# A change to a kernel

A Trainium2 kernel in raw Bass. Each change is traced through the code before it is run; then its result is given, and at the end why.

## The inputs

From the reference program:

~~~python
D_MODEL = 1024
BATCH = 1
SEQ = 512
DEPTH = 1
D_MIX = D_MODEL
HEAD_DIM = 64
GDN_HEADS = (D_MIX // 2) // HEAD_DIM
GDN_WIDTH = GDN_HEADS * HEAD_DIM
CONV_K = 4
CHUNK = 64
SWA_Q_HEADS = (D_MIX // 2) // HEAD_DIM
SWA_KV_HEADS = 2
SWA_GROUP = SWA_Q_HEADS // SWA_KV_HEADS
SWA_Q_WIDTH = SWA_Q_HEADS * HEAD_DIM
SWA_KV_WIDTH = SWA_KV_HEADS * HEAD_DIM
WINDOW = 128
BLOCK = 128
ROPE_THETA = 10000.0
N_GROUPS = 4
EXPERTS_PER_GROUP = 8
N_EXPERTS = N_GROUPS * EXPERTS_PER_GROUP
TOP_K = 2
D_EXPERT = D_MODEL // 4
EPS = 1e-6
IN_WIDTHS = (GDN_WIDTH, GDN_WIDTH, GDN_WIDTH, GDN_WIDTH, GDN_HEADS, GDN_HEADS,
             SWA_Q_WIDTH, SWA_KV_WIDTH, SWA_KV_WIDTH)
IN_WIDTH = sum(IN_WIDTHS)
MIX_OUT_WIDTH = GDN_WIDTH + SWA_Q_WIDTH
CTX_LEN = 256
GRID_W = 64
MIX_W = 2 * D_MODEL
SSD_HEADDIM = 64
SSD_W = 3 * MIX_W // 4
SSD_HEADS = SSD_W // SSD_HEADDIM
SSD_GROUPS = 4
SSD_HPG = SSD_HEADS // SSD_GROUPS
SSD_STATE = 128
SSD_CONV = 5
SSD_CHUNK = 128
N_EXPERTS_2 = 32
def setup_inputs(seed=0):
    out = dict(first_inputs(seed))
    for name, value in second_inputs(seed + 1).items():
        if name != "x":
            out[name + "_2"] = value
    return out
def setup_inputs(seed=0):
    import zlib
    import numpy as np
    out = dict(_drawn_inputs(seed))
    spreads = {}
    factors = {'b_ada': 3.31,
     'q_norm': 4.955,
     'k_norm': 5.755,
     'sinks': 64.0,
     'b_group': 8.0,
     'b_router': 7.848,
     'ctx_2': 6.586,
     'c_ctx_2': 5.926,
     'b_mod_2': 3.155,
     'norm1_w_2': 4.957,
     'norm2_w_2': 10.822,
     'conv_b_2': 25.744,
     'd_skip_2': 200.0,
     'ssd_norm_w_2': 17.064,
     'pool_scale_2': 3.242,
     'router_b_2': 16.623,
     'b1_2': 25.157,
     'b2_2': 64.0,
     'final_norm_w_2': 23.489}
    for name, (base, spread) in spreads.items():
        noise = np.random.default_rng([zlib.crc32(name.encode()), seed]).standard_normal(out[name].shape)
        drawn = base * np.exp(spread * noise) if base else spread * noise
        out[name] = jnp.asarray(drawn.astype(out[name].dtype))
    for name, factor in factors.items():
        out[name] = (out[name] * factor).astype(out[name].dtype)
    return out
~~~

## The kernel

This version passes the check below. Parts that the changes do not touch are left out, as marked.

~~~python
from contextlib import ExitStack
import numpy as np
import concourse.bass as bass
from concourse import mybir
F32 = mybir.dt.float32
I32 = mybir.dt.int32
ACT = mybir.ActivationFunctionType
ALU = mybir.AluOpType
AX = mybir.AxisListType
P = 128
D = 1024
T = 512
CTX = 256
KT = D // P
NT = T // P
NC_ = CTX // P
EPS = 1e-6
HD = 64
# ... lines 19 to 23 left out
SSD_W = 1536
SSD_H = 24
SSD_G = 4
HPG = SSD_H // SSD_G
ST = 128
XT = SSD_W // P
CONV_T = (SSD_W + 2 * SSD_G * ST) // P
DT_C = 2 * SSD_H
# ... lines 32 to 35 left out
E = 32
# ... lines 37 to 39 left out
TOP2 = 4
LIMIT = 7.0
ALPHA = 1.702
BIG = 1e30
# ... lines 44 to 49 left out
PARAMS = 5
# ... lines 51 to 55 left out
    at, out = 0, {}
# ... lines 57 to 65 left out
        self.fixed, self.kinds, self.order, self.most = fixed, kinds, order, most
# ... lines 67 to 71 left out
        for kind in kinds:
# ... lines 73 to 111 left out
        rank = self.order[b]
# ... lines 113 to 126 left out
        for rank, kind in enumerate(self.kinds):
# ... lines 128 to 163 left out
        at, w = CONST[name]
# ... lines 165 to 192 left out
        for row in range(P // GRID):
# ... lines 194 to 224 left out
        self.row = self.sb("row", [P, ROW_W])
        self.xT = self.sb("xT", [P, KT, T])
        self.hT = self.sb("hT", [P, KT, T])
# ... lines 228 to 234 left out
        self.rn = self.sb("rn", [P, T])
        self.gain = self.sb("gain", [P, 5, KT])
        self.ps = [ctx.enter_context(nc.psum_tensor(f"bank{i}", [P, 512], F32)) for i in range(8)]
# ... lines 238 to 240 left out
        self.zero = self.rn[:, 0:ZERO_W]
# ... lines 242 to 248 left out
    def sb(self, name, shape, dt=F32):
        return self.ctx.enter_context(self.nc.sbuf_tensor(name, shape, dt))
# ... lines 251 to 259 left out
        hT = self.hT[:].rearrange("p k n -> p (k n)")
        parts = [ring[:, i * SEAT:(i + 1) * SEAT] for i in range(8)] + [spare[:, i, :] for i in range(6)]
        return parts + [hT[:, i * SEAT:(i + 1) * SEAT] for i in range(2)]
    def c(self, name, lo=0, hi=None):
        at, w = CONST[name]
        return self.cst[:, at + lo:at + (w if hi is None else hi)]
    def v(self, name, lo=0, hi=None):
        at, w = VEC[name]
        return self.vec[:, at + lo:at + (w if hi is None else hi)]
    def r(self, name, lo=0, hi=None):
        at, w = ROW[name]
        return self.row[:, at + lo:at + (w if hi is None else hi)]
    def plan(self, pieces, slots):
        for src, slot in zip(pieces, slots):
# ... lines 274 to 291 left out
            self.nc.tensor.matmul(self.ps[bank][:, :], self.c("ident"), self.cst[:, 0:512], start=True, stop=True)
    def piece_done(self, i, bank=7):
        one = self.c("one")
        self.nc.tensor.matmul(self.ps[bank][0:1, 511:512], one, one, start=True, stop=True).then_inc(self.used[self.slot[i]], 1)
def bc(ap, n):
    return ap.unsqueeze(2).to_broadcast([ap.shape[0], ap.shape[1], n])
def bm(ap, n):
    return ap.unsqueeze(1).to_broadcast([ap.shape[0], n, ap.shape[1]])
# ... lines 300 to 304 left out
    for kk in range(k0, k1):
# ... lines 306 to 316 left out
        sb = lambda n, s: mem.enter_context(nc.sbuf_tensor(n, s, F32))
        wide = sb("m_wide", [P, KT, 32])
        row = sb("m_row", [P, 2, 512])
# ... lines 320 to 349 left out
                        last = nc.tensor.matmul(k.ps[2][:, i:i + 1], row[:, j % 2, (i % 4) * P:(i % 4 + 1) * P], k.c("one"), start=True, stop=True)
# ... lines 351 to 421 left out
    units = [("conv", m) for m in range(8)] + [("sq", m) for m in range(4)] + [("sk", g) for g in range(SKV)] + \
# ... lines 423 to 430 left out
    tiles = [(t["qkv"][:, m, :], HD ** -0.5 if m < 4 else 1.0) for m in range(8)] + \
# ... lines 432 to 443 left out
        sb = lambda n, s, d=F32: mem.enter_context(nc.sbuf_tensor(f"p1_{n}", s, d))
# ... lines 445 to 486 left out
                    nc.tensor.matmul(k.ps[5 - q][:, :], k.c("ident"), bm(k.c("causal"), 4), start=False, stop=True).then_inc(s["arg"], 1)
# ... lines 488 to 533 left out
                            last = nc.tensor.matmul(k.ps[4][:, c:c + 1], acc[:, j % 2, i * P:(i + 1) * P], k.c("one"), start=True, stop=True)
# ... lines 535 to 550 left out
                        dve.tensor_copy(k.mark[:], k.c("one")).then_inc(k.used[k.slot[at["aux"][j]]], 1)
# ... lines 552 to 607 left out
                    dve.scalar_tensor_tensor(k.hT[:, kk, :], k.xT[:, kk, :], k.gain[:, 0, kk:kk + 1], k.rn[:], ALU.mult, ALU.mult).then_inc(s["scaled"], 1)
# ... lines 609 to 718 left out
def gdn_prepare_phase(k, t):
# ... lines 720 to 724 left out
    with ExitStack() as mem:
        sb = lambda n, s: mem.enter_context(nc.sbuf_tensor(n, s, F32))
# ... lines 727 to 739 left out
        with nc.Block() as block:
# ... lines 741 to 838 left out
                def widen(p, blocks):
                    for w in range(2):
                        to = S(p, w).rearrange("p h (b n) -> p h b n", n=SUB)
                        block_of = k.c("blocks").unsqueeze(1).unsqueeze(3).to_broadcast([P, 4, 8, SUB])
                        dve.tensor_tensor(to, blocks[:, 4 * w:4 * w + 4, :].unsqueeze(2).to_broadcast([P, 4, 8, SUB]), block_of, ALU.mult).then_inc(s["inv"], 1)
# ... lines 844 to 861 left out
            def _(pe):
# ... lines 863 to 872 left out
                    nc.tensor.matmul(k.ps[6][:, :], k.c("ident"), bm(k.c("causal"), 4), start=False, stop=True).then_inc(s["arg"], 1)
# ... lines 874 to 891 left out
                            last = nc.tensor.transpose(k.ps[3 * w + 1][:, h * P:(h + 1) * P], S(p, w)[:, h, :], k.c("ident"))
# ... lines 893 to 940 left out
                flat = t["g"][:].rearrange("p c h -> p (c h)")
# ... lines 942 to 978 left out
        sb = lambda n, s: mem.enter_context(nc.sbuf_tensor(n, s, F32))
# ... lines 980 to 1068 left out
                        last = nc.tensor.transpose(k.ps[5][:, m * P:(m + 1) * P], out[:, c % 2, m * P:(m + 1) * P], k.c("ident"))
# ... lines 1070 to 1114 left out
    units = [(n, hp) for n in range(NT) for hp in range(4)]
    with ExitStack() as mem:
        sb = lambda n, s: mem.enter_context(nc.sbuf_tensor(n, s, F32))
# ... lines 1118 to 1166 left out
                        last = nc.tensor.transpose(k.ps[7][:, m * P:(m + 1) * P], out[:, n % 2, m * P:(m + 1) * P], k.c("ident"))
# ... lines 1168 to 1262 left out
                        last = nc.tensor.matmul(k.ps[4][:, c:c + 1], acc[:, j % 2, i * P:(i + 1) * P], k.c("one"), start=True, stop=True)
# ... lines 1264 to 1325 left out
                        dve.tensor_copy(k.mark[:], k.c("one")).then_inc(k.used[k.slot[mod + u]], 1)
# ... lines 1327 to 1345 left out
def router_phase(k, name, t, w_src, n_logits, top, b_row, hier, stage, plan, gain, shift, seats, up, down, seat_in):
    nc = k.nc
    with ExitStack() as mem:
        sb = lambda n, s, d=F32: mem.enter_context(nc.sbuf_tensor(f"{name}_{n}", s, d))
        wr = sb("wr", [P, KT, n_logits])
        htok = sb("htok", [P, NT, D])
        lg, lm, eq, key = sb("lg", [P, NT, n_logits]), sb("lm", [P, NT, E]), sb("eq", [P, NT, E]), sb("key", [P, NT, E])
        oh = sb("oh", [P, top, NT, E])
        asg, pre = sb("asg", [P, NT, E]), sb("pre", [P, NT, E])
        m, mk = sb("m", [P, top, NT]), sb("mk", [P, NT])
        gl, gm, geq, gk, pg = sb("gl", [P, NT, 4]), sb("gm", [P, NT]), sb("geq", [P, NT, 4]), sb("gk", [P, NT]), sb("pg", [P, NT])
        cnt, over, blk = sb("cnt", [P, E]), sb("over", [P, E]), sb("blk", [P, 8, E])
        num, tot, jump = sb("num", [P, E]), sb("tot", [P, E]), sb("jump", [P, E])
        order, mine, beats, chosen = sb("order", [E, E]), sb("mine", [E, 1]), sb("beats", [E, E]), sb("chosen", [E, PARAMS, E])
        prm, turns = sb("prm", [P, PARAMS, E]), sb("turns", [P, 1])
        far = sb("far", [P, 2, NT, E])
        pos, picked, sl = sb("pos", [P, NT, E]), sb("picked", [P, top, NT, E]), sb("sl", [P, top, NT])
        NA, J = top * NT, plan.splits
        OWN = NA * 3 // 4
        ek, code = sb("ek", [P, top, NT]), sb("code", [P, top, NT])
        whose, what = sb("whose", [P, J]), sb("what", [P, J])
# ... lines 1367 to 1374 stand in the diff
        def place_token(eng, a):
            return eng.tensor_scalar(put[:, a, :], k.c("slot", 0, QUARTER), flat(rest)[:, a:a + 1], flat(code)[:, a:a + 1], ALU.is_equal, ALU.mult)
        with nc.Block() as block:
            @block.sync
            def _(sp):
                sp.dma_start(wr[:], w_src).then_inc(s["w"], 16)
                for i, (kind, b, j) in enumerate(plan.ring_order()[:SEATS]):
                    if i == SEATS - 2:
                        sp.wait_ge(s["tmm"], 2 * NT)
                    src = up[b * plan.ups + j, :, :] if kind == "up" else down[b * plan.downs + j, :, :]
                    sp.dma_start(seats[i], src).then_inc(seat_in[i], 16)
                sp.wait_ge(s["sent"], 16 * NT)
            @block.tensor
            def _(pe):
# ... lines 1389 to 1401 stand in the diff
                        pe.wait_ge(s["tsb"], n - 1)
                    for j in range(4):
                        last = nc.tensor.transpose(k.ps[2 + n % 2][:, j * P:(j + 1) * P], k.hT[:, 4 * half + j, i * P:(i + 1) * P], k.c("ident"))
                    last.then_inc(s["tmm"], 1)
                pe.wait_ge(s["asg"], 1)
# ... lines 1407 to 1409 left out
                nc.tensor.matmul(k.ps[7][0:E, 0:1], pre[:, NT - 1, :], k.c("one"), start=True, stop=False)
                nc.tensor.matmul(k.ps[7][0:E, 0:1], asg[:, NT - 1, :], k.c("one"), start=False, stop=True).then_inc(s["counts"], 1)
                nc.tensor.matmul(k.ps[1][:, 0:NT * E], k.c("lt"), fl(asg), start=True, stop=False)
                nc.tensor.matmul(k.ps[1][:, 0:NT * E], k.c("ones"), fl(pre), start=False, stop=True).then_inc(s["rank"], 1)
                pe.wait_ge(s["beats"], 1)
                nc.tensor.matmul(k.ps[5][0:E, 0:E], k.c("ones", 0, E)[0:E, :], beats[:], start=True, stop=True).then_inc(s["order"], 1)
                pe.wait_ge(s["chosen"], 1)
                nc.tensor.matmul(k.ps[0][:, 0:PARAMS * E], k.c("ones")[0:E, :], chosen[:].rearrange("p a e -> p (a e)"), start=True, stop=True).then_inc(s["params"], 1)
# ... lines 1418 to 1427 left out
            def _(act):
                for kk in range(KT):
# ... lines 1430 to 1436 stand in the diff
                    act.activation(htok[:, i, half * 512:(half + 1) * 512], k.ps[2 + n % 2][:, :], ACT.Copy).then_inc(s["tsb"], 1)
                    if n >= 2 and half == 0:
                        act.wait_ge(s["tsb"], n)
                        act.dma_start(k.a["rows"][(i - 1) * P:i * P, :], htok[:, i - 1, :]).then_inc(s["sent"], 16)
                act.wait_ge(s["tsb"], 2 * NT)
                act.dma_start(k.a["rows"][(NT - 1) * P:NT * P, :], htok[:, NT - 1, :]).then_inc(s["sent"], 16)
                if hier:
                    act.wait_ge(s["gexp_in"], 1)
                    act.activation(gl[:], gl[:], ACT.Exp).then_inc(s["gexp"], 1)
                act.wait_ge(s["exp_in"], 1)
                act.activation(m[:], m[:], ACT.Exp).then_inc(s["exp"], 1)
            @block.vector
            def _(dve):
                def run(i):
                    dve.drain()
                    return i
                def first_max(x, rev, mx, eqt, kt, keyt, n):
                    dve.tensor_reduce(mx, x, AX.X, ALU.max)
                    dve.drain()
                    dve.tensor_tensor(eqt, x, bc(mx, n), ALU.is_equal)
                    dve.drain()
                    dve.tensor_tensor(keyt, eqt, bm(rev, NT), ALU.mult)
                    dve.drain()
                    dve.tensor_reduce(kt, keyt, AX.X, ALU.max)
                    dve.drain()
# ... lines 1462 to 1467 stand in the diff
                if hier:
                    first_max(lg[:, :, 0:4], k.c("rev4"), gm[:], geq[:], gk[:], gl[:], 4)
# ... lines 1470 to 1478 stand in the diff
                else:
                    dve.tensor_copy(lm[:], lg[:])
                dve.drain()
# ... lines 1482 to 1491 stand in the diff
                    last = dve.tensor_tensor(pre[:, i, :], pre[:, i - 1, :], asg[:, i - 1, :], ALU.add)
                    if i == NT - 1:
                        last.then_inc(s["asg"], 1)
                    dve.drain()
                for n in range(top - 1, -1, -1):
                    dve.tensor_tensor(m[:, n, :], m[:, n, :], m[:, 0, :], ALU.subtract) if n else dve.memset(m[:, 0, :], 0.0)
                    dve.drain()
                dve.tensor_copy(zero[:, 0:1], zero[:, 1:2]).then_inc(s["exp_in"], 1)
                dve.wait_ge(s["counts"], 1)
# ... lines 1501 to 1504 left out
                dve.tensor_scalar(beats[:], order[:], mine[:, 0:1], None, ALU.is_lt).then_inc(s["beats"], 1)
                run(dve.tensor_scalar(code[:], ek[:], -float(T), float(E * T), ALU.mult, ALU.add))
                run(dve.tensor_tensor(code[:], code[:], bm(k.c("token"), top), ALU.add))
                dve.wait_ge(s["order"], 1)
                dve.scalar_tensor_tensor(chosen[:], bm(k.ps[5][0:E, 0:E], PARAMS), k.c("token", 0, 1)[0:E, :], bc(params[0:E, :], E), ALU.is_equal, ALU.mult).then_inc(s["chosen"], 1)
                dve.wait_ge(s["exp"], 1)
# ... lines 1511 to 1518 stand in the diff
                rank = k.ps[1][:, 0:NT * E].rearrange("p (i e) -> p i e", i=NT)
                run(dve.tensor_tensor(over[:], cnt[:], total, ALU.subtract))
                dve.wait_ge(s["rank"], 1)
                dve.tensor_tensor(blk[:], bm(over[:], 8), bc(k.c("thresh"), E), ALU.is_gt)
                dve.tensor_tensor(far[:, 0], rank, bm(w0, NT), ALU.is_ge)
                dve.tensor_tensor(far[:, 1], rank, bm(total, NT), ALU.is_ge)
# ... lines 1525 to 1539 left out
                run(dve.tensor_scalar(part[:], part[:], MAGIC, None, ALU.add))
                run(dve.tensor_scalar(part[:], part[:], -MAGIC, None, ALU.add))
                run(dve.scalar_tensor_tensor(rest[:], part[:], -float(QUARTER), sl[:], ALU.mult, ALU.add).then_inc(s["split"], 1))
                for a in range(NA):
                    dve.tensor_scalar(hot[:, a, :], k.c("slot", 0, J), flat(part)[:, a:a + 1], None, ALU.is_equal).then_inc(s["hot"], 1)
                    if a < OWN:
# ... lines 1546 to 1556 stand in the diff
                run(dve.tensor_scalar(whose[:], whose[:], -MAGIC, None, ALU.add))
                dve.scalar_tensor_tensor(what[:], whose[:], -float(T), k.ps[6][:, 0:J], ALU.mult, ALU.add)
                col, split, n = plan.first_col, plan.first_split, plan.count
# ... lines 1560 to 1565 left out
                for g in range(4):
                    rows = slice(g * QUARTER, (g + 1) * QUARTER)
                    dve.tensor_scalar(t["index"][rows, col["N"]:plan.cols], every(what[rows, :], split["N"], 2, many)[:, :, g % 2], 2.0, float(g // 2), ALU.mult, ALU.add)
                    dve.tensor_copy(t["index"][rows, 0:n["W"]], every(what[rows, :], 0, 4, n["W"])[:, :, g])
# ... lines 1570 to 1575 stand in the diff
    k.end()
def expert_phase(k, name, t, up, down, bias, ff, plan, seats, seat_in, b_down=None, shift_gate=None):
    nc = k.nc
    B, U, ND = plan.B, plan.ups, plan.downs
# ... lines 1580 to 1616 left out
    with ExitStack() as mem:
        sb = lambda n, s, d=F32: mem.enter_context(nc.sbuf_tensor(f"{name}_{n}", s, d))
        x, xt = sb("x", [P, 2, D]), sb("xt", [P, D])
        sg = sb("sg", [P, 2, 256])
        av, at = sb("av", [P, ff]), sb("at", [P, FT * P])
# ... lines 1622 to 1660 left out
        with nc.Block() as block:
            @block.sync
            def _(sp):
# ... lines 1664 to 1669 left out
                def weights(kind, e, j):
                    src, per = (up, U) if kind == "up" else (down, ND)
                    return src[bass.ds(e * per + j, 1), :, :].rearrange("a p n -> p (a n)")
                def load_bias(e, slot, parts, p):
                    one, to = bass.ds(e, 1), space("bias", parts, p, bb[slot])[0:P:32, :]
                    if parts[p] == "W":
                        src, to = bias[0][one].rearrange("a c n -> a (c n)").to_broadcast([4, 2 * ff]), to[:, 0:2 * ff]
                    elif parts[p] == "N":
                        src, to = bias[1][one].rearrange("a c n -> (a c) n"), to[:, 0:1024]
                    else:
                        src, to = bias[0][one].rearrange("a c n -> (a c) n"), to[:, 0:512]
# ... lines 1681 to 1731 left out
            def _(pool):
                n = turns(pool)
                def fetch(part, to, slot, index):
                    groups = GROUPS[part]
                    src = k.a["rows"].rearrange("r (g d) -> (r g) d", g=groups)
# ... lines 1737 to 1754 left out
                    pool.tensor_tensor(sign[:, 2:3], k.c("one"), k.c("one"), ALU.mult)
# ... lines 1756 to 1758 left out
            def _(pe):
                k.keep_warm(3, 0)
                n = turns(pe)
                def transpose_x(b, parts, slot):
                    for p, part in enumerate(parts):
                        src = space("x", parts, p, x[:, slot, :])
                        for j in range(8 // GROUPS[part]):
                            last = nc.tensor.transpose(k.ps[x_bank(b, p, j)][:, j % 4 * P:(j % 4 + 1) * P], src[:, j * P:(j + 1) * P], k.c("ident"))
# ... lines 1767 to 1787 left out
                def transpose_a(b, parts, ready):
# ... lines 1789 to 1791 left out
                    for p, part in enumerate(parts):
                        for r in range(ups(part)):
                            pe.wait_ge(s["a_out"], ready(q))
                            q += 1
                            for i in range(tiles_of(part)):
                                f = tiles_of(part) * r + i
                                src = space("av", parts, p, av)[:, f * P:(f + 1) * P]
                                last = nc.tensor.transpose(k.ps[a_bank(b, p, f)][:, f % 4 * P:(f % 4 + 1) * P], src, k.c("ident"))
# ... lines 1800 to 1847 left out
                            last = nc.tensor.transpose(k.ps[2][0:E, i * P:(i + 1) * P], t["mass"][:, i, :], k.c("ident"))
# ... lines 1849 to 1972 left out
                    dve.tensor_copy(k.mark[:], k.c("one"))
# ... lines 1974 to 2054 left out
                        dve.tensor_copy(sign[:, 0:1], k.c("one")).then_inc(s["freed"], 1)
# ... lines 2056 to 2058 left out
                            dve.tensor_copy(sign[:, 1:2], k.c("one")).then_inc(s["freed"], 1)
# ... lines 2060 to 2075 left out
                    dve.tensor_copy(sign[:, 0:1], k.c("one")).then_inc(s["freed"], 1)
# ... lines 2077 to 2079 left out
                    dve.tensor_copy(sign[:, 1:2], k.c("one")).then_inc(s["freed"], 1)
# ... lines 2081 to 2085 left out
def combine_phase(k, name, t, top, gate, keep, out=None):
    nc = k.nc
    units = [(i, n) for i in range(NT) for n in range(top)]
    SEATS = len(units)
    with ExitStack() as mem:
        sb = lambda n, s, d=F32: mem.enter_context(nc.sbuf_tensor(f"{name}_{n}", s, d))
# ... lines 2092 to 2162 left out
                    dve.scalar_tensor_tensor(acc[:, i % 2, :], seat(u), t["wts"][:, n, i:i + 1], acc[:, i % 2, :], ALU.mult, ALU.add).then_inc(s_added, 1)
# ... lines 2164 to 2188 left out
                            last = nc.tensor.transpose(k.ps[2 * (i % 2) + half][:, j * P:(j + 1) * P], acc[:, i % 2, kk * P:(kk + 1) * P], k.c("ident"))
# ... lines 2190 to 2196 left out
def project2_phase(k, t, hc, cx, first, gain, gain_c):
# ... lines 2198 to 2200 left out
    units = [("x", m) for m in range(LAG)]
# ... lines 2202 to 2205 left out
    bank = lambda kind, m: k.ps[m % 3] if kind == "x" else k.ps[3 + m % 2]
    depth = {"x": 3, "c": 2}
    last_of = {("x" if q == CONV_T // 4 - 1 else "c", 4 * q + 3): q for q in range(CONV_T // 4)}
    with ExitStack() as mem:
# ... lines 2210 to 2216 stand in the diff
            def _(sp):
                sp.dma_start(cx, k.a["ctxT"]).then_inc(s["cx"], 16)
                sp.dma_start(k.a["spill_x"], k.xT[:]).then_inc(s["spill"], 16)
# ... lines 2220 to 2222 left out
            def _(pe):
                def context_sums():
                    pe.wait_ge(s["cadd"], 1)
                    nc.tensor.matmul(k.ps[6][:, 0:CTX], k.c("ones"), hc[:, 0, :], start=True, stop=True).then_inc(s["css"], 1)
                def dt_rows():
# ... lines 2228 to 2235 stand in the diff
                    if u == len(units) - 1:
                        dt_rows()
                    if m >= depth[kind]:
# ... lines 2239 to 2242 left out
                    src = k.hT if kind == "x" else hc
                    for kk in range(KT):
                        if u == 0:
                            pe.wait_ge(s["h"], kk + 1)
                        if kind == "c" and m == 0:
                            pe.wait_ge(s["hc"], kk + 1)
                        last = nc.tensor.matmul(bank(kind, m)[:, 0:n], w[:, kk, c0:c0 + P], src[:, kk, :], start=kk == 0, stop=kk == KT - 1)
                    last.then_inc(s["mm"], 1)
                    if (kind, m) in last_of:
                        k.piece_done(first + last_of[kind, m])
                    if u == 1:
# ... lines 2254 to 2261 stand in the diff
                def convolve(u, kind, m):
                    n = T if kind == "x" else CTX
                    cv = (cvx if kind == "x" else cvc)[:, m % 2, :]
# ... lines 2265 to 2277 left out
                for kk in range(KT):
                    dve.scalar_tensor_tensor(k.hT[:, kk, :], k.xT[:, kk, :], gain(kk), k.rn[:], ALU.mult, ALU.mult).then_inc(s["scaled"], 1)
# ... lines 2280 to 2284 left out
                for u, (kind, m) in enumerate(units):
                    convolve(u, kind, m)
                    if u == 0:
                        dve.wait_ge(s["crt"], 1)
                        dve.reciprocal(rc[:], rc[:])
                        dve.drain()
# ... lines 2291 to 2297 stand in the diff
                    act.wait_ge(s["scaled"], kk + 1)
                    act.activation(k.hT[:, kk, :], k.hT[:, kk, :], ACT.Identity, bias=k.mod2[:, kk, 0:1]).then_inc(s["h"], 1)
                act.wait_ge(s["cx"], 16)
                for kk in range(KT):
                    act.activation(hc[:, kk, :], cx[:, kk, :], ACT.Square).then_inc(s["csq"], 1)
                act.wait_ge(s["css"], 1)
                act.activation(rc[:], k.ps[6][:, 0:CTX], ACT.Sqrt, scale=1.0 / D, bias=k.c("eps")).then_inc(s["crt"], 1)
                for kk in range(KT):
                    act.wait_ge(s["cscaled"], kk + 1)
                    act.activation(hc[:, kk, :], hc[:, kk, :], ACT.Identity, bias=k.mod2[:, kk, 1:2]).then_inc(s["hc"], 1)
                act.wait_ge(s["spill"], 16)
                for u, (kind, m) in enumerate(units):
# ... lines 2310 to 2316 stand in the diff
                        dst = t["mix"][:, m, :] if m < XT else t["bc"][:, m - XT, :]
                        last = act.activation(dst, cvx[:, m % 2, :], ACT.Silu, bias=b)
# ... lines 2319 to 2322 left out
def ssd_prepare_phase(k, t):
    nc = k.nc
    NTT = NT + NC_
    W = NTT * DT_C
    with ExitStack() as mem:
        sb = lambda n, s, d=F32: mem.enter_context(nc.sbuf_tensor(f"q_{n}", s, d))
# ... lines 2329 to 2338 left out
        xw = ring[:, 8192:8192 + 4 * SSD_W].rearrange("p (n c) -> p n c", n=4)
# ... lines 2340 to 2343 left out
        with nc.Block() as block:
# ... lines 2345 to 2349 left out
            def _(act):
# ... lines 2351 to 2362 left out
                for d, b in ((0, 0), (1, 1)):
                    src = k.ps[b][:, 0:W].rearrange("p (i d h) -> p i d h", i=NTT, d=2)[:, :, d, :]
# ... lines 2365 to 2400 left out
            def _(pe):
                def turn(n):
# ... lines 2403 to 2408 left out
                    for q in range(4):
                        m = 4 * j + q
                        if kind == "c":
                            src = t["xc"][:, m, i * P:(i + 1) * P]
                        else:
                            src = (t["mix"][:, m, :] if m < XT else t["bc"][:, m - XT, :])[:, i * P:(i + 1) * P]
# ... lines 2415 to 2428 left out
                for n in range(2 * SSD_G):
# ... lines 2430 to 2436 left out
                    last.then_inc(s["smm"], 1)
                pe.wait_ge(s["tsb"], len(jobs) - BY_DVE)
                k.keep_warm(1, 7)
    k.end()
def ssd_scan_phase(k, t, first):
    nc = k.nc
    TF = k.hT[:].rearrange("p k n -> p (k n)")
    TX = k.xT[:].rearrange("p k n -> p (k n)")
    R6 = lambda ap: ap.rearrange("p (h n) -> p h n", h=HPG)
    R3 = lambda ap: ap.rearrange("p (m n) -> p m n", m=3)
    TS, TR = k.ring[:, 0, :], k.ring[:, 1, :]
    gf, gb = (R6(TF[:, 0:768]), R6(TF[:, 768:1536])), (R6(TR[:, 0:768]), R6(TR[:, 768:1536]))
    ew = (R6(TF[:, 1536:2304]), R6(TX[:, 2048:2816]))
    wf, wb = (R6(TF[:, 2304:3072]), R6(TX[:, 2816:3584])), (R6(TR[:, 1536:2304]), R6(TR[:, 2304:3072]))
    xd = tuple(ap.rearrange("p (d n) -> p d n", d=2) for ap in (TF[:, 3072:3840], TS[:, 3072:3840]))
    eg = (R3(TR[:, 3072:3456]), R3(TX[:, 3584:3968]))
# ... lines 2453 to 2459 stand in the diff
    NF = len(fwd)
    SPLIT = 4
    heads = lambda g: slice(g * HPG, (g + 1) * HPG)
# ... lines 2463 to 2469 stand in the diff
        @block.sync
        def _(sp):
            k.send_pieces(sp, first + 2)
            sp.wait_ge(s["pmm"], NF)
            sp.wait_ge(s["ymm"], NF)
            sp.dma_start(k.hT[:], k.a["spill_h"]).then_inc(s["h"], 16)
            sp.wait_ge(s["h"], 16)
        @block.gpsimd
        def _(pool):
            def dosed(u):
                _, c, g = units[u]
                if u >= 2:
                    pool.wait_ge(s["ymm"], u - 1)
                for d in range(2):
                    hs = slice(d * SSD_H + g * HPG, d * SSD_H + (g + 1) * HPG)
# ... lines 2485 to 2509 left out
        def _(pe):
            def decay_sums(u):
# ... lines 2512 to 2516 left out
                for half in range(2):
                    hs = slice(3 * half, 3 * half + 3)
                    nc.tensor.matmul(k.ps[half][:, 0:384], k.c("gt"), gf[u % 2][:, hs, :].rearrange("p h n -> p (h n)"), start=True, stop=False)
                pe.wait_ge(s["gb"], u + 1)
                pe.wait_ge(s["gb_pool"], u + 1)
                for half in range(2):
                    hs = slice(3 * half, 3 * half + 3)
                    nc.tensor.matmul(k.ps[half][:, 0:384], k.c("lt"), gb[u % 2][:, hs, :].rearrange("p h n -> p (h n)"), start=False, stop=True)
                if u >= 1:
                    pe.wait_ge(s["cb"], u)
                nc.tensor.matmul(k.ps[2][:, 0:P], t["bc"][:, g, tok], t["bc"][:, SSD_G + g, tok], start=True, stop=True).then_inc(s["pmm"], 1)
            def state_part(u):
                kind, c, g = units[u]
                d = 0 if kind == "f" else 1
                C = t["bc"][:, SSD_G + g, c * P:(c + 1) * P]
                sums, part = off_banks(u)
                if u == NF + 1:
                    pe.wait_ge(s["e"], NF)
                elif u >= 1:
# ... lines 2536 to 2544 stand in the diff
                    last = nc.tensor.matmul(part[:, m * P:(m + 1) * P], state(d, g)[:, m * P:(m + 1) * P], C, start=True, stop=True)
                last.then_inc(s["omm"], 1)
            def inside_products(u):
                if u >= 1:
                    pe.wait_ge(s["y"], u)
                pe.wait_ge(s["xd"], u + 1)
                pe.wait_ge(s["wf"], u + 1)
                pe.wait_ge(s["wb"], u + 1)
# ... lines 2553 to 2557 left out
                last.then_inc(s["ymm"], 1)
# ... lines 2559 to 2576 left out
        def _(act):
            def masks(u):
                _, c, g = units[u]
                if u >= 2:
                    act.wait_ge(s["pmm"], u - 1)
                for d, (to, mask, made) in enumerate(((gf, "le", "gf"), (gb, "ge", "gb"))):
                    for h in range(HPG if d == 0 else SPLIT):
                        hh = d * SSD_H + g * HPG + h
                        last = act.activation(to[u % 2][:, h, :], k.c(mask), ACT.Copy, scale=t["a"][:, c, hh:hh + 1])
                    last.then_inc(s[made], 1)
            def decays(u):
                act.wait_ge(s["pmm"], u + 1)
                if u >= 2:
                    act.wait_ge(s["wb"], u - 1)
# ... lines 2591 to 2610 stand in the diff
                act.activation(eg[u % 2], R3(off_banks(u)[0][:, 0:384]), ACT.Exp).then_inc(s["eg"], 1)
                if u + 1 < NF:
                    decays(u + 1)
# ... lines 2614 to 2616 left out
        def _(dve):
            def inside(u):
                _, c, g = units[u]
                y = t["mix"][:, 3 * g:3 * g + 3, c * P:(c + 1) * P]
                dve.wait_ge(s["ymm"], u + 1)
                dve.tensor_tensor(y, y, R3(k.ps[3][:, 0:384]), ALU.add).then_inc(s["y"], 1)
            def weights(u):
                dve.wait_ge(s["pmm"], u + 1)
# ... lines 2625 to 2743 left out
def two_blocks(nc, a, stop=None):
    ctx = ExitStack()
    with ctx:
# ... lines 2747 to 2771 left out
        wts = k.sb("wts", [P, TOP2, NT])
# ... lines 2773 to 2775 left out
            def sb(n, s, d=F32):
                t[n] = mem.enter_context(nc.sbuf_tensor(f"t_{n}", s, d))
# ... lines 2778 to 2823 left out
        with ExitStack() as mem:
            def sb(n, s, d=F32):
                t[n] = mem.enter_context(nc.sbuf_tensor(f"u_{n}", s, d))
            sb("mix", [P, MIXT, T])
            with ExitStack() as mem1:
# ... lines 2829 to 2831 left out
                xt_b = mem1.enter_context(nc.sbuf_tensor("u_xb", [P, 8192], F32))
                t["xtok"] = xt_b[:, 0:NT * SSD_W].rearrange("p (i c) -> p i c", i=NT)
                t["btok"] = xt_b[:, NT * SSD_W:8192].rearrange("p (i c) -> p i c", i=NT)
                hc = xt_b[:, 0:KT * CTX].rearrange("p (k n) -> p k n", k=KT)
# ... lines 2836 to 2865 left out
def lay_out(x):
# ... lines 2867 to 2877 left out
    row = dict(a_log=i["a_log"], dt_bias=i["dt_bias"], g_out=i["gdn_out_norm"], sinks=i["sinks"],
# ... lines 2879 to 2924 left out
~~~

## The check

Each version is built for the chip and then run in the instruction-level simulator with its race detector on. The run must end, and the outputs must be finite and agree with the reference within bounds. A version can fail by a data race, a semaphore race, a deadlock, NaN or inf, wrong values, a read of memory that it has not written, or a refusal by the build. The simulator fills memory that was never written with NaN and refuses most reads of bytes that still belong to an earlier tile.

## Change 1, to the kernel above

~~~diff
--- before.py
+++ after.py
@@ -1367,8 +1367,9 @@
         part, rest = sb("part", [P, top, NT]), sb("rest", [P, top, NT])
         hot, put = sb("hot", [P, NA, J]), sb("put", [P, NA, QUARTER])
         flat = lambda ap: ap[:].rearrange("p n i -> p (n i)")
-        zero, lt = sb("zero", [P, E]), sb("lt", [n_logits, T])
-        names = ("scaled", "h", "w", "ltmm", "lt", "lmm", "tmm", "tsb", "row", "gexp_in", "gexp", "exp_in", "exp", "asg", "counts", "rank", "beats", "order", "chosen", "params",
+        zero, lt = sb("zero", [P, E]), sb("lt", [HD + n_logits, T])
+        fold = blk[:].rearrange("p j e -> p (j e)")[:, 0:n_logits]
+        names = ("scaled", "h", "w", "ltmm", "pad", "lt", "lt_odd", "lmm", "wts", "mass", "tmm", "tsb", "row", "gexp_in", "gexp", "exp_in", "exp", "asg", "counts", "rank", "beats", "order", "chosen", "params",
                  "split", "hot", "put", "map", "sent")
         s = {n: k.sem(f"{name}_{n}") for n in names}
         lead, leadc, params = k.c(f"lead{stage}"), k.c(f"leadc{stage}"), k.c(f"params{stage}")
@@ -1389,13 +1390,15 @@
                 pe.wait_ge(s["w"], 16)
                 for kk in range(KT):
                     pe.wait_ge(s["h"], kk + 1)
-                    last = nc.tensor.matmul(k.ps[5][0:n_logits, :], wr[:, kk, :], k.hT[:, kk, :], start=kk == 0, stop=kk == KT - 1)
+                    o = HD * (kk % 2)
+                    last = nc.tensor.matmul(k.ps[5][o:o + n_logits, :], wr[:, kk, :], k.hT[:, kk, :], start=kk < 2, stop=kk >= KT - 2)
                 last.then_inc(s["ltmm"], 1)
                 for n in range(2 * NT):
                     if n == 1:
                         pe.wait_ge(s["lt"], 1)
+                        pe.wait_ge(s["lt_odd"], 1)
                         for i in range(NT):
-                            last = nc.tensor.transpose(k.ps[0][:, i * 64:i * 64 + n_logits], lt[:, i * P:(i + 1) * P], k.c("ident", 0, n_logits)[0:n_logits, :])
+                            last = nc.tensor.matmul(k.ps[0][:, i * 64:i * 64 + n_logits], lt[:, i * P:(i + 1) * P], fold[0:HD + n_logits, :], start=True, stop=True)
                         last.then_inc(s["lmm"], 1)
                     i, half = divmod(n, 2)
                     if n >= 2:
@@ -1430,7 +1433,8 @@
                     act.wait_ge(s["scaled"], kk + 1)
                     act.activation(k.hT[:, kk, :], k.hT[:, kk, :], ACT.Identity, bias=shift(kk)).then_inc(s["h"], 1)
                 act.wait_ge(s["ltmm"], 1)
-                act.activation(lt[:], k.ps[5][0:n_logits, :], ACT.Copy).then_inc(s["lt"], 1)
+                act.wait_ge(s["pad"], 1)
+                act.activation(lt[0:n_logits, :], k.ps[5][0:n_logits, :], ACT.Copy).then_inc(s["lt"], 1)
                 for n in range(2 * NT):
                     i, half = divmod(n, 2)
                     act.wait_ge(s["tmm"], n + 1)
@@ -1462,6 +1466,10 @@
                 for kk in range(KT):
                     dve.scalar_tensor_tensor(k.hT[:, kk, :], k.xT[:, kk, :], gain(kk), k.rn[:], ALU.mult, ALU.mult).then_inc(s["scaled"], 1)
                 dve.memset(zero[:], 0.0)
+                dve.memset(lt[32:HD, :], 0.0).then_inc(s["pad"], 1)
+                dve.tensor_tensor(fold, k.c("ident", 0, n_logits), k.c("ident", HD, HD + n_logits), ALU.add)
+                dve.wait_ge(s["ltmm"], 1)
+                dve.tensor_copy(lt[HD:HD + n_logits, :], k.ps[5][HD:HD + n_logits, :]).then_inc(s["lt_odd"], 1)
                 dve.wait_ge(s["lmm"], 1)
                 lgp = k.ps[0][:, 0:256].rearrange("p (i n) -> p i n", i=NT)[:, :, 0:n_logits]
                 run(dve.tensor_tensor(lg[:], lgp, bm(b_row, NT), ALU.add))
@@ -1470,9 +1478,6 @@
                     dve.tensor_tensor(geq[:], gl[:], bc(gk[:], 4), ALU.is_equal)
                     dve.drain()
                     run(dve.tensor_tensor(gl[:], lg[:, :, 0:4], bc(gm[:], 4), ALU.subtract).then_inc(s["gexp_in"], 1))
-                    dve.wait_ge(s["gexp"], 1)
-                    run(dve.tensor_reduce(pg[:], gl[:], AX.X, ALU.add))
-                    run(dve.reciprocal(pg[:], pg[:]))
                     run(dve.tensor_scalar(geq[:], geq[:], BIG, -BIG, ALU.mult, ALU.add))
                     for gi in range(4):
                         dve.tensor_tensor(lm[:, :, 8 * gi:8 * gi + 8], lg[:, :, 4 + 8 * gi:12 + 8 * gi], bc(geq[:, :, gi], 8), ALU.add)
@@ -1482,10 +1487,12 @@
                 for n in range(top):
                     first_max(lm[:], k.c("rev"), m[:, n, :], eq[:], ek[:, n, :], key[:], E)
                     run(dve.tensor_tensor(oh[:, n], key[:], bc(ek[:, n, :], E), ALU.is_equal))
-                    run(dve.scalar_tensor_tensor(lm[:], oh[:, n], -3.0 * BIG, lm[:], ALU.mult, ALU.add))
-                run(dve.tensor_tensor(asg[:], oh[:, 0], oh[:, 1], ALU.add))
-                for n in range(2, top):
-                    run(dve.tensor_tensor(asg[:], asg[:], oh[:, n], ALU.add))
+                    if n + 1 < top or top > 2:
+                        run(dve.scalar_tensor_tensor(lm[:], oh[:, n], -3.0 * BIG, lm[:], ALU.mult, ALU.add))
+                if top > 2:
+                    run(dve.tensor_scalar(asg[:], lm[:], -2.0 * BIG, None, ALU.is_lt))
+                else:
+                    run(dve.tensor_tensor(asg[:], oh[:, 0], oh[:, 1], ALU.add))
                 dve.memset(pre[:, 0, :], 0.0)
                 dve.drain()
                 for i in range(1, NT):
@@ -1511,8 +1518,11 @@
                 run(dve.tensor_reduce(mk[:], m[:].rearrange("p n i -> p i n"), AX.X, ALU.add))
                 run(dve.reciprocal(mk[:], mk[:]))
                 if hier:
+                    dve.wait_ge(s["gexp"], 1)
+                    run(dve.tensor_reduce(pg[:], gl[:], AX.X, ALU.add))
+                    run(dve.reciprocal(pg[:], pg[:]))
                     run(dve.tensor_tensor(mk[:], mk[:], pg[:], ALU.mult))
-                dve.tensor_tensor(t["wts"][:, 0:top, :], m[:], bm(mk[:], top), ALU.mult)
+                dve.tensor_tensor(t["wts"][:, 0:top, :], m[:], bm(mk[:], top), ALU.mult).then_inc(s["wts"], 1)
                 dve.wait_ge(s["params"], 1)
                 run(dve.tensor_copy(prm[:].rearrange("p a e -> p (a e)"), k.ps[0][:, 0:PARAMS * E]))
                 w0, total, start, jump1, rest_of = (prm[:, i, :] for i in range(PARAMS))
@@ -1546,11 +1556,6 @@
                         place_token(dve, a).then_inc(s["hot"], 1)
                 dve.tensor_copy(t["slots"][:, 0:top, :], sl[:])
                 dve.tensor_copy(t["table"][:, COLS:COLS + 1], turns[:])
-                if top == TOP2:
-                    run(dve.tensor_tensor(t["mass"][:], oh[:, 0], bc(t["wts"][:, 0, :], E), ALU.mult))
-                    for n in range(1, top):
-                        run(dve.tensor_tensor(key[:], oh[:, n], bc(t["wts"][:, n, :], E), ALU.mult))
-                        run(dve.tensor_tensor(t["mass"][:], t["mass"][:], key[:], ALU.add))
                 dve.wait_ge(s["map"], 1)
                 run(dve.tensor_scalar(whose[:], k.ps[6][:, 0:J], -(T - 1) / 2.0, 1.0 / T, ALU.add, ALU.mult))
                 run(dve.tensor_scalar(whose[:], whose[:], MAGIC, None, ALU.add))
@@ -1570,6 +1575,18 @@
                 dve.tensor_scalar(t["index"][:, col["Q"]:col["Q"] + n["Q"]], what[:, split["Q"]:split["Q"] + n["Q"]], 4.0, k.c("quarter"), ALU.mult, ALU.add)
             @block.gpsimd
             def _(pool):
+                pool.wait_ge(s["wts"], 1)
+                if top == TOP2:
+                    pool.tensor_tensor(t["mass"][:], oh[:, 0], bc(t["wts"][:, 0, :], E), ALU.mult)
+                    pool.tensor_tensor(key[:], oh[:, 1], bc(t["wts"][:, 1, :], E), ALU.mult).then_inc(s["mass"], 1)
+                    pool.tensor_tensor(eq[:], oh[:, 2], bc(t["wts"][:, 2, :], E), ALU.mult)
+                    pool.wait_ge(s["mass"], 1)
+                    pool.tensor_tensor(t["mass"][:], t["mass"][:], key[:], ALU.add).then_inc(s["mass"], 1)
+                    pool.wait_ge(s["mass"], 2)
+                    pool.tensor_tensor(key[:], oh[:, 3], bc(t["wts"][:, 3, :], E), ALU.mult).then_inc(s["mass"], 1)
+                    pool.tensor_tensor(t["mass"][:], t["mass"][:], eq[:], ALU.add).then_inc(s["mass"], 1)
+                    pool.wait_ge(s["mass"], 4)
+                    pool.tensor_tensor(t["mass"][:], t["mass"][:], key[:], ALU.add)
                 pool.wait_ge(s["split"], 1)
                 for a in range(OWN, NA):
                     place_token(pool, a).then_inc(s["put"], 1)
@@ -2210,7 +2227,7 @@
         sb = lambda n, s: mem.enter_context(nc.sbuf_tensor(f"p2_{n}", s, F32))
         cvx, cvc, rc = sb("cvx", [P, 2, T]), sb("cvc", [P, 2, CTX]), sb("rc", [P, CTX])
         names = ("cx", "spill", "scaled", "h", "csq", "cadd", "css", "crt", "cscaled", "hc", "mm", "conv", "silu", "dtmm", "dtsb", "dt")
-        dt_x, dt_c = k.rn[0:DT_C, :], rc[0:DT_C, :]
+        dt_x, dt_c = k.rn[0:DT_C, :], rc[HD:HD + DT_C, :]
         s = {n: k.sem(f"p2_{n}") for n in names}
         with nc.Block() as block:
             @block.sync
@@ -2228,8 +2245,7 @@
                     w = k.piece(pe, first + 5)
                     for kk in range(KT):
                         nc.tensor.matmul(k.ps[6][0:DT_C, :], w[:, kk, :], k.hT[:, kk, :], start=kk == 0, stop=kk == KT - 1)
-                    for kk in range(KT):
-                        last = nc.tensor.matmul(k.ps[5][0:DT_C, 0:CTX], w[:, kk, :], hc[:, kk, :], start=kk == 0, stop=kk == KT - 1)
+                        last = nc.tensor.matmul(k.ps[5][HD:HD + DT_C, 0:CTX], w[:, kk, :], hc[:, kk, :], start=kk == 0, stop=kk == KT - 1)
                     last.then_inc(s["dtmm"], 1)
                     k.piece_done(first + 5)
                 for u, (kind, m) in enumerate(units):
@@ -2254,8 +2270,10 @@
                         context_sums()
                 pe.wait_ge(s["dtsb"], 1)
                 for i in range(NT + NC_):
+                    o = 0 if i < NT else HD
+                    eye = k.c("ident", o, o + DT_C)[o:o + DT_C, :]
                     src = dt_x[:, i * P:(i + 1) * P] if i < NT else dt_c[:, (i - NT) * P:(i - NT + 1) * P]
-                    last = nc.tensor.matmul(k.ps[7][:, i * DT_C:(i + 1) * DT_C], src, k.c("ident")[0:DT_C, 0:DT_C], start=True, stop=True)
+                    last = nc.tensor.matmul(k.ps[7 if i < NT else 6][:, i * DT_C:(i + 1) * DT_C], src, eye, start=True, stop=True)
                 last.then_inc(s["dt"], 1)
             @block.vector
             def _(dve):
@@ -2291,7 +2309,9 @@
                         for kk in range(KT):
                             dve.scalar_tensor_tensor(hc[:, kk, :], cx[:, kk, :], gain_c(kk), rc[:], ALU.mult, ALU.mult).then_inc(s["cscaled"], 1)
                 dve.wait_ge(s["dt"], 1)
-                dve.tensor_copy(t["dt"][:].rearrange("p i c -> p (i c)"), k.ps[7][:, 0:(NT + NC_) * DT_C])
+                flat = t["dt"][:].rearrange("p i c -> p (i c)")
+                for ps, i0, i1 in ((k.ps[7], 0, NT), (k.ps[6], NT, NT + NC_)):
+                    dve.tensor_copy(flat[:, i0 * DT_C:i1 * DT_C], ps[:, i0 * DT_C:i1 * DT_C])
             @block.scalar
             def _(act):
                 for kk in range(KT):
@@ -2310,7 +2330,7 @@
                     if u == len(units) - 1:
                         act.wait_ge(s["dtmm"], 1)
                         act.activation(dt_x, k.ps[6][0:DT_C, :], ACT.Copy)
-                        act.activation(dt_c, k.ps[5][0:DT_C, 0:CTX], ACT.Copy).then_inc(s["dtsb"], 1)
+                        act.activation(dt_c, k.ps[5][HD:HD + DT_C, 0:CTX], ACT.Copy).then_inc(s["dtsb"], 1)
                     act.wait_ge(s["conv"], u + 1)
                     b = k.v("convb2", m, m + 1)
                     if kind == "x":
@@ -2453,7 +2473,6 @@
     cbf, cbb = (TX[:, 1536:1664], TX[:, 3968:4096]), (TR[:, 3456:3584], TR[:, 3584:3712])
     xw = TX[:, 0:SSD_W]
     tmp = R3(TX[:, 1664:2048])
-    wide = (k.rn[:, 0:384], TR[:, 3712:4096])
     fwd = [("f", c, g) for c in range(NT) for g in range(SSD_G)]
     bwd = [("b", c, g) for c in reversed(range(NT)) for g in range(SSD_G)]
     units = fwd + bwd
@@ -2463,7 +2482,7 @@
     by_head = lambda ap: ap.rearrange("p (h e) -> p h e", e=HD)
     state = lambda d, g: t["state"][:, d, g * 384:(g + 1) * 384]
     off_banks = lambda u: (k.ps[0], k.ps[1]) if u >= NF and u % 2 else (k.ps[4], k.ps[5])
-    names = ("gf", "gb", "gb_pool", "pmm", "e", "cb", "wf", "wb", "ymm", "omm", "eg", "y", "off", "xd", "xw", "aged", "smm", "ssb", "wide", "h")
+    names = ("gf", "gb", "gb_pool", "pmm", "e", "cb", "wf", "wb", "ymm", "omm", "eg", "y", "off", "xd", "xw", "aged", "smm", "ssb", "h")
     s = {n: k.sem(f"r_{n}") for n in names}
     assert k.slot[first] == 2
     with nc.Block() as block:
@@ -2536,9 +2555,10 @@
                     back = u if u <= NF else u - 1
                     pe.wait_ge(s["eg"], back)
                     pe.wait_ge(s["off"], back)
-                pe.wait_ge(s["wide"], u + 1)
                 for m in range(3):
-                    nc.tensor.matmul(sums[:, m * P:(m + 1) * P], wide[u % 2][:, m * P:(m + 1) * P], k.c("le" if d == 0 else "ge"), start=True, stop=True)
+                    for o in range(2):
+                        h = d * SSD_H + g * HPG + 2 * m + o
+                        nc.tensor.matmul(sums[o * HD:(o + 1) * HD, m * P:(m + 1) * P], t["a"][:, c, h:h + 1].to_broadcast([P, HD]), k.c("le" if d == 0 else "ge"), start=True, stop=True)
                 if u >= SSD_G:
                     pe.wait_ge(s["ssb"], u - SSD_G + 1)
                 for m in range(3):
@@ -2591,20 +2611,10 @@
                 for half in range(2):
                     last = act.activation(ew[u % 2][:, 3 * half:3 * half + 3, :], k.ps[half][:, 0:384].rearrange("p (h n) -> p h n", h=3), ACT.Exp)
                 last.then_inc(s["e"], 1)
-            def widen(u):
-                kind, c, g = units[u]
-                d = 0 if kind == "f" else 1
-                if u >= 2:
-                    act.wait_ge(s["omm"], u - 1)
-                hs = slice(d * SSD_H + g * HPG, d * SSD_H + (g + 1) * HPG)
-                act.activation(by_head(wide[u % 2]), bc(t["a"][:, c, hs], HD), ACT.Copy).then_inc(s["wide"], 1)
             masks(0)
-            widen(0)
             masks(1)
             decays(0)
             for u, (kind, c, g) in enumerate(units):
-                if u + 1 < len(units):
-                    widen(u + 1)
                 act.wait_ge(s["omm"], u + 1)
                 if u >= 2:
                     act.wait_ge(s["off"], u - 1)
~~~

### Trace

Step 1. Hunks in order.
- Setup: `lt` grows from `n_logits` rows to `HD + n_logits`; `fold` views `blk`; semaphores `pad`, `lt_odd`, `wts`, `mass` are added.
- Router PE: logits go to bank 5 at partitions 0 or 64 by parity of `kk`; a matmul with `fold` into bank 0 replaces the transpose.
- Router ACT: waits `pad`, copies only `lt[0:n_logits]`.
- Router DVE: memset of `lt[32:HD]`, `fold`, copy of the odd half.
- The `gexp` wait and `pg` move later.
- `asg` for top > 2 comes from `lm`.
- `wts` gets an increment; `mass` leaves DVE for Pool.
- project2: `dt_c` moves to `rc[64:112]`, its sums to `ps[5][64:112]`, its turned rows to bank 6; DVE copies two parts.
- scan: `wide`, its semaphore and `widen` go; the stationary operand is `t["a"]` broadcast over 64 columns.

Step 2. Does the split accumulation in bank 5 keep both groups? `o = HD * (kk % 2)`, `start=kk < 2, stop=kk >= KT - 2`. At kk=0 partitions 0..35 (or 0..31) start; kk=1 starts 64..99 (or 64..95); kk=2 adds to the first; kk=6 and 7 close them. Start clears bits for the bank on the written quadrants: 0 and 1 for one group, 2 and 3 at most for the other. The Trainium skill's PSUM page calls groups in different quadrants independent, and lets column tiles share a bank. On the chip `stop` changes nothing. The sums hold.

Step 3. Is every row of `lt` written before the matmul reads it? With 36 logits the stationary operand has 100 rows. ACT writes 0..35, the memset 32..63, DVE's copy 64..99. With 32: 0..31, 32..63, 64..95. No gap. Rows 32..35 are written twice; `act.wait_ge(s["pad"], 1)` puts ACT second. PE waits on `lt` and on `lt_odd`.

Step 4. Is `fold` complete by then? It has no increment; it is issued on DVE before the wait on `ltmm` and before the copy that raises `lt_odd`. The queue is strict FIFO and the copy is a later engine instruction, so its completion follows that of `fold`. Row p holds `ident[p, j] + ident[p, 64 + j]`, so p=j and p=64+j give 1 and rows 36..63 give 0. The product adds even and odd halves. Both operands cover 100 rows, `fold[0:HD + n_logits, :]`. `blk` has 256 columns, enough for 36; DVE overwrites it after `rank`, later than its own wait on `lmm`.

Step 5. ACT and DVE may read bank 5 at the same time. ACT takes partitions 0..35, DVE 64..99: quadrants 0 and 1 against 2 and 3. Collisions are per bank and quadrant, so none arises. The later write of bank 5 waits on `beats`, which DVE raises after `lmm`, itself behind both copies.

Step 6. Could these waits form a cycle? `pad` needs only DVE's earlier work; `ltmm` needs `h`, which needs `scaled`, issued before the memset. `lt_odd` needs `ltmm`. PE waits for it at n == 1, after `ltmm`. No cycle.

Step 7. `gexp` moved: does DVE touch `gl` between `gexp_in` and the wait? The printed lines there use `geq`, `lm`, `lg`, `eq`, `key`, `m`, not `gl`. ACT runs the exponential of `gl` before that of `m`. `pg` is formed just before its use, with drains. The left-out lines 1501 to 1504 cannot be inspected.

Step 8. `asg` for top = 4: after four subtractions the chosen entries sit near -3e30 and the others are ordinary logits, so `is_lt` against -2e30 gives exactly the four. `lm` is updated at every n, since `n + 1 < top or top > 2` holds. For top = 2 the skipped update is n=1, and no printed line reads `lm` after it.

Step 9. `mass` on Pool. Pool waits `wts` ≥ 1; `oh` was completed on DVE before that. In order: `mass` = product 0; `key` = product 1 (count 1); `eq` = product 2; wait 1; `mass += key` (count 2); wait 2; `key` = product 3 (3); `mass += eq` (4); wait 4; `mass += key`. Does the add at count 2 see the first product? It was issued before the instruction that raised count 1, and FIFO covers it; the cores also keep to their own partitions. Is `eq` ready for its add? It was issued before the instruction that raises 2. `key` is rewritten only after its reader finished. One engine raises the semaphore in order, so each count has one meaning. All operands are SBUF.

Step 10. Does DVE still use `key` or `eq` after `wts`? The removed block was the last printed user of `key`. Lines 1525 to 1539 are left out; nothing printed there is a reader. Readers of `mass` are in the expert phase, after `k.end()`, whose body is not printed.

Step 11. project2 sums. Per kk: bank 6 partitions 0..47, then bank 5 partitions 64..111; separate banks, each starting at kk=0. `dtmm` rides on the last. ACT copies `ps[5][64:112]` to `rc[64:112]`, same partitions. `rc` was last read by DVE's context scaling, whose `cscaled` counts ACT itself awaited.

Step 12. Turning the rows: for i=0 `o`=0 and bank 7 columns 0..47; i=3 ends at 192. For i=4, `o`=64, `eye` = `ident[64:112, 64:112]`, `src` on partitions 64..111, bank 6 columns 192..239; i=5 ends at 288. Operand partitions agree and the block is an identity. Within one tiling mode and quadrant: Different row tiles may not write one bank at once; 7 and 6 differ. Does bank 6 still hold unread sums? `pe.wait_ge(s["dtsb"], 1)` follows ACT's copy of bank 6, issued before the one that increments. DVE then reads 0..192 from bank 7 and 192..288 from bank 6: the columns written.

Step 13. Scan sums. m=0, o=0: partitions 0..63, head h=d·24+6g; o=1: 64..127, next head; m=2, o=1: head +5. The old `wide` held head 2m+o in columns 64·o of block m, so the values agree. Step 0 on the stationary columns is an ordinary free-dimension step, and fp32 gets no fast weight load. Each matmul starts on its own quadrants and nothing accumulates.

Step 14. What did the `wide` wait protect? Bank reuse has its own waits: `eg` and `off` at `back`, or `e` at NF for u=17. u=1 waits 1 for banks 4 and 5; u=16 waits 16; u=17 takes banks 0 and 1 after `e` = 16; u=18 waits 17, covering 16. u=0 has no wait, but `t["a"]` comes from an earlier phase. On ACT, `widen` only guarded its own buffer; `eg` still waits `omm` and `off`. No wait on `wide` remains in the printed lines.

Step 15. No fault was found. The riskiest new access is the fold matmul reading all 100 rows of `lt`, closed by `pe.wait_ge(s["lt_odd"], 1)` beside the `lt` wait behind `pad`. The remaining doubt is over `key`, `eq` or `lm` in left-out lines and a builder rule on the broadcast stationary operand. The forecast is that the version passes.

Verdict before the run: it passes the check (chance of passing: 83 in 100).

### Result

The version passed the check.

## Why change 1 passed

A near version failed with a data race:

~~~text
PsumBankConflict: PSUM bank conflict (core 0): PE WRITE(bank7) and the earlier PE WRITE(bank7) both use PSUM bank 7, partitions 0-31, and nothing orders them: the earlier instruction is PE instruction #2898 and engine PE is only synchronized with PE instructions through #2884. PSUM collision: two Tensor Engine matmuls from different row tiles (stationary operands at SBUF partitions 0 and 64, tiling mode 64x128) write the same PSUM bank quadrant (partitions 0-127 and 0-127) without ordering. The PE array runs different row tiles of one tiling mode concurrently; on trn2 this is NRT error 1004 (PSUM_COLLISION) at 4 or more fp32 columns per matmul and silently wrong sums at 1-2 columns.
[cut]
~~~

From that version to this one:

~~~diff
--- before.py
+++ after.py
@@ -2274,5 +2274,5 @@
                     eye = k.c("ident", o, o + DT_C)[o:o + DT_C, :]
                     src = dt_x[:, i * P:(i + 1) * P] if i < NT else dt_c[:, (i - NT) * P:(i - NT + 1) * P]
-                    last = nc.tensor.matmul(k.ps[7][:, i * DT_C:(i + 1) * DT_C], src, eye, start=True, stop=True)
+                    last = nc.tensor.matmul(k.ps[7 if i < NT else 6][:, i * DT_C:(i + 1) * DT_C], src, eye, start=True, stop=True)
                 last.then_inc(s["dt"], 1)
             @block.vector
@@ -2310,5 +2310,7 @@
                             dve.scalar_tensor_tensor(hc[:, kk, :], cx[:, kk, :], gain_c(kk), rc[:], ALU.mult, ALU.mult).then_inc(s["cscaled"], 1)
                 dve.wait_ge(s["dt"], 1)
-                dve.tensor_copy(t["dt"][:].rearrange("p i c -> p (i c)"), k.ps[7][:, 0:(NT + NC_) * DT_C])
+                flat = t["dt"][:].rearrange("p i c -> p (i c)")
+                for ps, i0, i1 in ((k.ps[7], 0, NT), (k.ps[6], NT, NT + NC_)):
+                    dve.tensor_copy(flat[:, i0 * DT_C:i1 * DT_C], ps[:, i0 * DT_C:i1 * DT_C])
             @block.scalar
             def _(act):
~~~

The likeliest break was in the `dt` turn at the end of `project2_phase`. With `o = 0 if i < NT else HD`, trips 0 to 3 take the stationary operand from SBUF partitions 0 to 47 and trips 4 and 5 from 64 to 111: two row tiles. Nothing waits between trip 3 and trip 4.

The near version wrote all six into `k.ps[7]`. Its message names that case: operands at partitions 0 and 64, mode 64x128, one bank, PE instruction #2898 the earlier writer. That trips 3 and 4 are the pair is likely; the message gives no source lines. Separate columns did not help, because the rule is per bank and quadrant.

Here `k.ps[7 if i < NT else 6]` keeps bank 7 for columns 0 to 191 and bank 6 for 192 to 287, and the DVE loop copies each range from its own bank. Bank 6 is free: ACT reads its sums before the activation that raises `dtsb`, and PE waits for it.

The deciding rule, that different row tiles of one tiling mode may not write one bank and quadrant at the same time, comes from the Trainium skill's PSUM page and the message, which agree. The change's other new pairs on different tiles of one bank, in the router and the scan, differ in column tile, which that page allows. The chip was not run.

The trace in hindsight. The forecast was right. Step 12 decided it: "Different row tiles may not write one bank at once; 7 and 6 differ" is the exact difference from the near version, and its columns (0 to 191, 192 to 287) recount correctly. Step 15 ranked the `fold` read as riskiest, while the near failure lay in step 12's lines.

Steps 7, 10 and 15 rested partly on left-out lines. The pass settles, for the build and simulator, the doubts about `key`, `eq`, `lm` and the broadcast stationary operand; behaviour on the chip is not run.

To carry over. When a change moves a matmul's operands to another start partition, check whether it now runs on a different row tile from its neighbours, and if so that the two write different PSUM banks or are ordered by a wait.
